# A change to a kernel

A Trainium2 kernel in raw Bass. Each change is traced through the code before it is run; then its result is given, and at the end why.

## The inputs

From the reference program:

~~~python
D_MODEL = 2048
BATCH = 1
SEQ = 512
DEPTH = 1
DEC_BATCH = 8
DEC_SEQ = 4
PAST_LEN = 4096
PAGE_SIZE = 128
MIX_A = D_MODEL // 2
MIX_B = D_MODEL - MIX_A
GDN_HEADS = 8
GDN_DK = MIX_A // GDN_HEADS
GDN_DV = MIX_A // GDN_HEADS
QK_W = GDN_HEADS * GDN_DK
QKV_W = 2 * QK_W + GDN_HEADS * GDN_DV
CONV_W = 4
CHUNK = 64
POOL_WINDOWS = (2, 4, 8, 16)
POOL_GROUPS = len(POOL_WINDOWS)
POOL_CH = MIX_B // POOL_GROUPS
POOL_BUF = max(POOL_WINDOWS) - 1
N_MEM = 256
X_HEADS = 4
X_HEAD_DIM = D_MODEL // X_HEADS
EPS = 1e-6
COL_ZA = QKV_W
COL_A = COL_ZA + GDN_HEADS * GDN_DV
COL_B = COL_A + GDN_HEADS
COL_U = COL_B + GDN_HEADS
COL_ZB = COL_U + MIX_B
IN_COLS = COL_ZB + MIX_B
kernel_name = "hymba_gdn_pool_memxattn_step"
_drawn_inputs = setup_inputs
def setup_inputs(seed: int = 0) -> dict:
    key = jax.random.key(seed)
    ks = jax.random.split(key, 26)
    f32 = jnp.float32
    n_l = DEPTH
    def nrm(k, shape, scale):
        return jax.random.normal(k, shape, f32) * scale
    def gain(k, shape):
        return 1.0 + 0.02 * jax.random.normal(k, shape, f32)
    dt = jnp.exp(jax.random.uniform(ks[11], (n_l, GDN_HEADS), f32, math.log(1e-3), math.log(1e-1)))
    dt_bias = dt + jnp.log(-jnp.expm1(-dt))
    a_log = jnp.log(jax.random.uniform(ks[12], (n_l, GDN_HEADS), f32, 1.0, 16.0))
    return {
        "x_prompt": nrm(ks[0], (BATCH, SEQ, D_MODEL), 1.0),
        "x_sample": nrm(ks[1], (DEC_BATCH, DEC_SEQ, D_MODEL), 1.0),
        "mem_prompt": nrm(ks[2], (BATCH, N_MEM, D_MODEL), 1.0),
        "cache_mem_k": nrm(ks[3], (n_l, DEC_BATCH, N_MEM, X_HEADS, X_HEAD_DIM), 1.0),
        "cache_mem_v": nrm(ks[4], (n_l, DEC_BATCH, N_MEM, X_HEADS, X_HEAD_DIM), 1.0),
        "state_delta": nrm(ks[5], (n_l, DEC_BATCH, GDN_HEADS, GDN_DK, GDN_DV), 0.1),
        "state_conv": nrm(ks[6], (n_l, DEC_BATCH, CONV_W - 1, QKV_W), 1.0),
        "state_pool": nrm(ks[7], (n_l, DEC_BATCH, POOL_BUF, MIX_B), 1.0),
        "norm_mix": gain(ks[8], (n_l, D_MODEL)),
        "w_in": nrm(ks[9], (n_l, D_MODEL, IN_COLS), D_MODEL ** -0.5),
        "conv_w": nrm(ks[10], (n_l, CONV_W, QKV_W), CONV_W ** -0.5),
        "a_log": a_log,
        "dt_bias": dt_bias,
        "gdn_norm": gain(ks[13], (n_l, GDN_DV)),
        "pool_w": nrm(ks[14], (n_l, POOL_GROUPS, POOL_CH, POOL_CH), POOL_CH ** -0.5),
        "pool_scale": gain(ks[15], (n_l, MIX_B)),
        "w_out": nrm(ks[16], (n_l, D_MODEL, D_MODEL), D_MODEL ** -0.5),
        "norm_mem": gain(ks[17], (n_l, D_MODEL)),
        "norm_cross": gain(ks[18], (n_l, D_MODEL)),
        "w_cq": nrm(ks[19], (n_l, D_MODEL, D_MODEL), D_MODEL ** -0.5),
        "w_ck": nrm(ks[20], (n_l, D_MODEL, D_MODEL), D_MODEL ** -0.5),
        "w_cv": nrm(ks[21], (n_l, D_MODEL, D_MODEL), D_MODEL ** -0.5),
        "w_co": nrm(ks[22], (n_l, D_MODEL, D_MODEL), D_MODEL ** -0.5),
        "norm_final": gain(ks[23], (D_MODEL,)),
    }
def setup_inputs(seed=0):
    import zlib
    import numpy as np
    out = dict(_drawn_inputs(seed))
    spreads = {}
    factors = {'gdn_norm': 7.543,
     'pool_scale': 8.0,
     'norm_mem': 2.824,
     'norm_cross': 8.0,
     'norm_final': 2.868}
    for name, (base, spread) in spreads.items():
        noise = np.random.default_rng([zlib.crc32(name.encode()), seed]).standard_normal(out[name].shape)
        drawn = base * np.exp(spread * noise) if base else spread * noise
        out[name] = jnp.asarray(drawn.astype(out[name].dtype))
    for name, factor in factors.items():
        out[name] = (out[name] * factor).astype(out[name].dtype)
    return out
~~~

## The kernel

This version passes the check below. Parts that the changes do not touch are left out, as marked.

~~~python
from contextlib import ExitStack
import numpy as np
import concourse.bass as bass
from concourse import mybir
F32 = mybir.dt.float32
F32R = mybir.dt.float32r
ALU = mybir.AluOpType
ACT = mybir.ActivationFunctionType
AX_X = mybir.AxisListType.X
P = 128
D = 2048
KT = D // P
SEQ = 512
NB, NT = 8, 4
NS = NB * NT
TOK = SEQ + NS
HALF = TOK // 2
HEADS = 8
# ... lines 19 to 34 left out
CSEG = 3 + NT
EXTN = 3 + SEQ + NB * CSEG
YN = EXTN - 3
USEG = BUF + NT
UN = BUF + SEQ + NB * USEG
NTILE = 128
C_ID, C_ONE, C_INCL, C_LEV = 0, 128, 256, 384
C_SUB = C_LEV + (LEVELS - L0) * P
# ... lines 43 to 49 stand in the diff
C_REQ = NCONST
NCONST_ALL = C_REQ + NB * NS
G_MIX, G_MEM, G_CROSS, G_FINAL, G_GDN, G_POOL = 0, 16, 32, 48, 64, 65
NGAIN = 73
NCONV = 4 * NQKV
def constants():
    c = np.zeros((P, NCONST_ALL), np.float32)
    j, i = np.arange(P)[:, None], np.arange(P)[None, :]
    def level(s, j, i):
        return (i // (2 * s) == j // (2 * s)) & ((i // s) % 2 == 1) & ((j // s) % 2 == 0)
    c[:, C_ID:C_ID + P] = np.eye(P)
# ... lines 61 to 64 left out
    c[:, C_SUB:C_SUB + P] = -1.0 * ((i // BLK == j // BLK) & (i > j))
    c[:, C_BLK:C_BLK + P] = i // BLK == j // BLK
    c[:, C_E16:C_E16 + BLK] = j % BLK == np.arange(BLK)[None, :]
# ... lines 68 to 74 stand in the diff
    c[:, C_LNQ] = -0.5 * np.log(P)
    c[:, C_REQ:] = (np.arange(NS)[None, :] // NT == np.arange(NB)[:, None]).reshape(1, NB * NS)
    return c
class Reused:
    def __init__(self, sem, left_at):
        self.sem, self.left_at = sem, left_at
    def at(self, v):
        return v + self.left_at
def build(nc, t):
    with ExitStack() as ctx:
        ARENA, ARENA_END = 16512, 229344
        def sem(name):
            return ctx.enter_context(nc.semaphore(name))
        def put(name, shape, dtype, at):
            return nc.alloc_sbuf_tensor_at(name, [P] + list(shape), dtype, offset=ARENA + 4 * at)
        def area(start, end):
            pos = [start]
            def take(name, shape, dtype=F32):
                n = int(np.prod(shape))
                o = put(name, shape, dtype, pos[0])
                pos[0] += -(-n // 8) * 8
                assert pos[0] <= end, (name, pos[0], end)
                return o
# ... lines 98 to 111 left out
        cst = keep("cst", [NCONST])
        gain = keep("gain", [NGAIN])
        convw = keep("convw", [4, 3, HEADS])
        cols = keep("cols", [4, 5, HEADS])
        stat = keep("stat", [16])
        M_W = keep.pos[0]
        M_HIMIX = M_END - KT * TOK
        M_DELTA = M_W + 3400
        M_ROWS = M_END - 576
        ident = cst[:, C_ID:C_ID + P]
        ones = cst[:, C_ONE:C_ONE + P]
        eps_col = cst[:, C_EPS:C_EPS + 1]
        pj = ctx.enter_context(nc.psum_tensor("pj", [P, 4, 512], F32))
        dk = ctx.enter_context(nc.psum_tensor("dk", [P, 4, 512], F32))
# ... lines 126 to 129 left out
        def at_least(eng, s, v):
            if not (isinstance(v, int) and v <= 0):
                if isinstance(s, Reused):
                    eng.wait_ge(s.sem, s.at(v))
                else:
                    eng.wait_ge(s, v)
# ... lines 136 to 165 left out
        def cast_high(act, stage, j, q):
# ... lines 167 to 172 left out
            act.activation(high[q % 2][:], raw[q][:], ACT.Copy).then_inc(hi_cast, 1)
# ... lines 174 to 206 left out
        take = area(M_W, M_END - 576)
# ... lines 208 to 262 left out
        def store_keys_turned(sp, j):
            sp.wait_ge(pj_read, 4 * j + 4)
            sp.dma_start(kT_d[bass.ds(4 * j, 4), :, :].rearrange("k p r -> p k r"), kts[:]).then_inc(kts_stored, 16)
        def store_k_or_v(sp, j, v):
            dst = (t["mem_v_prompt"] if v else t["mem_k_prompt"])[0, 0].rearrange("(m p) h d -> p m (h d)", p=P)
            sp.wait_ge(mst_ready, 4 * j + 4)
            sp.dma_start(dst[:, :, bass.ds((j - 4 if v else j) * 512, 512)], mst[:]).then_inc(mst_stored, 16)
        def sp_mem(sp):
            sp.dma_start(xin[0][:], t["mem_prompt"][0, 0:P, :]).then_inc(x_loaded, 16)
            sp.dma_start(cst[:], t["consts"][:, 0:NCONST]).then_inc(const_loaded, 16)
# ... lines 273 to 285 left out
            def group(j, v, x, store_v):
                for q in range(4):
# ... lines 288 to 292 left out
                    if q == 2 and x == "x":
# ... lines 294 to 297 left out
                        else:
                            sp.dma_start(xin[0][:], t["x_prompt"][0, bass.ds(j * P + P, P), :]).then_inc(x_loaded, 16)
# ... lines 300 to 313 left out
        def pe_mem(pe):
# ... lines 315 to 317 left out
            pe.transpose(dk[:, 3, P:P + NCONV], vrow[0:NCONV, 1, :], ident[0:NCONV, 0:NCONV]).then_inc(vec_turned, 1)
# ... lines 319 to 369 left out
        def act_mem(act):
# ... lines 371 to 377 left out
            def group(j, x, keys):
                rows = NS if x == "sample" else P
                for q in range(4):
# ... lines 381 to 390 left out
                    act.activation(kts[:, q, :], product(q, MEM), ACT.Copy).then_inc(pj_read, 1)
# ... lines 392 to 451 left out
        hc = low_area("hc", [4, 5])
# ... lines 453 to 455 left out
        take = area(M_DELTA, M_ROWS)
        kq = take("kq", [3, TOK])
        vs = take("vs", [TOK])
        gcb = take("gcb", [TOK])
        betab = take("betab", [TOK])
        dd = take("dd", [2, TOK])
        at_ = take("at", [CH, P])
        lt = take("lt", [CH, P])
# ... lines 464 to 472 stand in the diff
        zraw = take("zraw", [TOK])
        zs = take("zs", [TOK])
# ... lines 475 to 477 left out
        kds = take("kds", [P])
        rs_s = take("rs_s", [P])
        vns = take("vns", [P])
        mixo = put("mixo", [KT, TOK], F32, M_B)
# ... lines 482 to 486 left out
        ds_, dbs, lts, us, ats, rt, tmp, qs_, os_ = (smp[:, i, :] for i in range(9))
        incl = cst[:, C_INCL:C_INCL + P]
# ... lines 489 to 494 stand in the diff
         conv_step, conv_done) = (sem(n) for n in (
            "row_ready", "row_stored", "row_loaded", "s0_loaded", "hw_ready", "hc_ready", "ext_state", "ext_turned",
            "st_ready", "st_stored", "conv_step", "conv_done"))
        (qk_silu, vz_silu, sq_done, ssq_done, ln_done, rn_done, d_ready, d_exp, eg_ready, kq_normed, qg_ready,
         dmi_ready, db_ready, kk_done, at_ready, lt_ready, u_ready, kd_ready, v_turned, vb_ready) = (
            sem(n) for n in (
                "qk_silu", "vz_silu", "sq_done", "ssq_done", "ln_done", "rn_done", "d_ready", "d_exp", "eg_ready",
                "kq_normed", "qg_ready", "dmi_ready", "db_ready", "kk_done", "at_ready", "lt_ready",
                "u_ready", "kd_ready", "v_turned", "vb_ready"))
        tt_done, t_next = sem("tt_done"), sem("t_next")
        t0_done, t_ready, ltm_ready, p1_done, p1_ready, tu_done, u_next = (
# ... lines 506 to 511 stand in the diff
         rt_turned, rs_ready, vns_done, vns_ready, vx_ready, os_done, os_ready, s0_scaled, sup_done, s0_new,
         s0_stored) = (sem(n) for n in (
            "ks_done", "r_ready", "vn_done", "vn_ready", "so_done", "s_ready", "s_stored", "ksq_done", "qs_ready",
            "rt_step", "rt_ready", "rt_turned", "rs_ready", "vns_done", "vns_ready", "vx_ready", "os_done", "os_ready",
            "s0_scaled", "sup_done", "s0_new", "s0_stored"))
# ... lines 517 to 523 stand in the diff
        ab_raw = take("ab_raw", [KT, 16])
        ab_f = take("ab_f", [KT, 64])
        ab_hi = take("ab_hi", [KT, 64], F32R)
        ab_lo = take("ab_lo", [KT, 64], F32R)
        take = area(M_B, M_B + 10 * TOK)
        r_x, r_e, r_w, r_l, r_g, r_h = (take(f"r_{n}", [TOK]) for n in "xewlgh")
        r_beta, r_egl, r_nb = (take(f"r_{n}", [TOK]) for n in ("beta", "egl", "nb"))
        head_col = put("head_col", [4], F32, M_W + 8192 - 8)
        ab_loaded, ab_zero, ab_ready, ab_high, ab_low, ab_done, rowa, rowd, col_turned, cols_ready = (sem(n) for n in (
            "ab_loaded", "ab_zero", "ab_ready", "ab_high", "ab_low", "ab_done", "rowa", "rowd", "col_turned",
            "cols_ready"))
        H_ = slice(0, HEADS)
        def sp_rows(sp, q):
            if q is None:
                sp.wait_ge(x_turned, 48)
                sp.wait_ge(xts_stored, 80)
                with nc.allow_non_contiguous_dma(reason="16 columns"):
                    sp.dma_start(ab_raw[:], w_in[:, :, COL_A:COL_A + 16]).then_inc(ab_loaded, 16)
                    sp.dma_start(head_col[H_, 0:1], t["dt_bias"].rearrange("o h -> h o")).then_inc(ab_loaded, 16)
                    sp.dma_start(head_col[H_, 1:2], t["a_log"].rearrange("o h -> h o")).then_inc(ab_loaded, 16)
            if q == 3:
                sp.wait_ge(row_ready, 1)
                sp.dma_start(row_d[0], r_g[H_, :]).then_inc(row_stored, 16)
                sp.dma_start(row_d[1], r_beta[H_, :]).then_inc(row_stored, 16)
# ... lines 548 to 564 left out
        def act_rows(act, q):
# ... lines 566 to 570 left out
            if q == 0:
                act.wait_ge(ab_ready, 1)
                act.activation(ab_hi[:], ab_f[:], ACT.Copy).then_inc(ab_high, 1)
# ... lines 574 to 588 left out
        def dve_rows(dve, q):
# ... lines 590 to 596 left out
            if q == 1:
# ... lines 598 to 610 left out
                for s in (1, 2, 4, 8, 16, 32, 64, 128):
# ... lines 612 to 620 left out
                    if s < NT:
                        last = dve.tensor_tensor(b[:, :, s:NT], a[:, :, s:NT], a[:, :, 0:NT - s], ALU.add)
                    step(last)
                    src, dst = dst, src
                a, b = (r[H_, 0:SEQ].rearrange("p (c n) -> p c n", c=CH) for r in (r_g, r_egl))
                dve.tensor_tensor(b, a[:, :, P - 1:P].to_broadcast([HEADS, CH, P]), a, ALU.subtract)
                a, b = (r[H_, SEQ:TOK].rearrange("p (c n) -> p c n", c=NB) for r in (r_g, r_egl))
                step(dve.tensor_tensor(b, a[:, :, NT - 1:NT].to_broadcast([HEADS, NB, NT]), a, ALU.subtract))
                assert rd[0] == ROWD_GC
            if q == 2:
                dve.wait_ge(rowa, 9)
                dve.scalar_tensor_tensor(r_nb[H_, :], r_nb[H_, :], -1.0, r_beta[H_, :], ALU.mult, ALU.mult).then_inc(row_ready, 1)
# ... lines 633 to 639 stand in the diff
            pe.wait_ge(row_ready, 1)
# ... lines 641 to 647 stand in the diff
        def ext_sample(x):
            return x[:, 3 + SEQ:EXTN].rearrange("p (b s) -> p b s", b=NB)
        def pool_ext(pool, h, q):
# ... lines 651 to 655 left out
            pool.tensor_copy(ext_sample(ext)[:, :, 0:3], sct[:, q, bass.ds(h, 1), :, :]).then_inc(ext_state, 1)
# ... lines 657 to 661 left out
        def act_take(act, h, q):
            act.wait_ge(tile_done, 4 * (8 + h) + q + 1)
            if q == 3:
# ... lines 665 to 667 left out
                act.activation(halves(zraw[:]), product(q), ACT.Copy).then_inc(pj_read, 1)
# ... lines 669 to 673 left out
            act.activation(ext_sample(ext)[:, :, 3:CSEG],
                           pj[:, b + 1, SEQ - HALF:HALF].rearrange("p (b t) -> p b t", b=NB), ACT.Copy).then_inc(pj_read, 1)
        def pe_ext(h, q):
            def step(pe):
                pe.wait_ge(ecol_ready, 3 * h + q + 1)
                pe.transpose(pj[0:3, 2 * (q % 2), 0:P], ext[:, SEQ:SEQ + 3], ident)
                pe.transpose(pj[0:24, 2 * (q % 2), P:2 * P], ecol[:].rearrange("p b j -> p (b j)"), ident).then_inc(ext_turned, 1)
            return step
        def act_st(act, h, q):
# ... lines 683 to 685 left out
            act.activation(st[0:24, q, 1, :], pj[0:24, 2 * (q % 2), P:2 * P], ACT.Copy).then_inc(st_ready, 1)
# ... lines 687 to 691 left out
        def dve_conv(dve, h, q):
            if q == 0:
                at_least(dve, conv_done, 3 * h)
                dve.tensor_copy(hw[:], convw[:, :, :, bass.ds(h, 1)].rearrange("p j g o -> p j (g o)")).then_inc(hw_ready, 1)
# ... lines 696 to 701 left out
                dve.wait_ge(conv_step, 9 * h + 3 * q + j)
                a = dve.scalar_tensor_tensor(y, ext[:, j:j + YN], hw[:, j, q:q + 1], y, ALU.mult, ALU.add)
                a.then_inc(conv_step if j < 3 else conv_done, 1)
# ... lines 705 to 710 stand in the diff
                act.wait_ge(conv_done, 3 * n + 3)
                for y, o in ((yq[:, 0], kq[:, 1]), (yq[:, 1], kq[:, 0])):
                    act.activation(o[:, 0:SEQ], y[:, 0:SEQ], ACT.Silu)
                    a = act.activation(sample3(o), ext_sample(y)[:, :, 0:NT], ACT.Silu)
                a.then_inc(qk_silu, 1)
                act.wait_ge(qk_silu, n + 1)
                act.activation(SQ[:], kq[:, 0:2], ACT.Square).then_inc(sq_done, 1)
                act.activation(vs[:, 0:SEQ], yq[:, 2, 0:SEQ], ACT.Silu)
                act.activation(sample3(vs), ext_sample(yq[:, 2])[:, :, 0:NT], ACT.Silu)
# ... lines 720 to 729 left out
                act.activation(rn[:, TOK:2 * TOK], rn[:, TOK:2 * TOK], ACT.Exp, scale=-0.5,
                               bias=cst[:, C_LNQ:C_LNQ + 1]).then_inc(rn_done, 1)
                act.wait_ge(d_ready, n + 1)
                act.activation(dd[:, 0, 0:SEQ], dd[:, 0, 0:SEQ], ACT.Exp)
                act.activation(ds_[S_, :], ds_[S_, :], ACT.Exp).then_inc(d_exp, 1)
                act.activation(gcb[:], gcb[:], ACT.Exp).then_inc(eg_ready, 1)
# ... lines 736 to 738 left out
            if q == 2:
                cast()
                act.wait_ge(t0_done, n + 1)
                act.activation(tt_, dk[:, 0, :].rearrange("p (c n) -> p c n", c=CH), ACT.Copy).then_inc(t_ready, 1)
                for l in range(L0, LEVELS):
                    act.wait_ge(p1_done, NLEV * n + l - L0 + 1)
                    act.activation(p1, dk[:, 0, :].rearrange("p (c n) -> p c n", c=CH), ACT.Copy).then_inc(p1_ready, 1)
# ... lines 746 to 748 left out
            if q == 3:
                act.wait_ge(so_done, 4 * n + 4)
                act.wait_ge(vx_ready, n + 1)
# ... lines 752 to 762 left out
        def substitute(eng, n):
            for j in range(BLK - 1):
                eng.wait_ge(sub_step, NSUB * n + 2 * j + 1)
                eng.tensor_tensor(xt[:, :, j + 1:BLK], rep[:, :, j, j + 1:BLK],
                                  xs[:, :, j:j + 1].to_broadcast([P, CH + 1, BLK - 1 - j]), ALU.mult).then_inc(sub_step, 1)
                eng.wait_ge(sub_step, NSUB * n + 2 * j + 2)
                eng.tensor_tensor(xs[:, :, j + 1:BLK], xs[:, :, j + 1:BLK], xt[:, :, j + 1:BLK], ALU.add).then_inc(sub_step, 1)
        def start_columns(eng):
            eng.tensor_copy(xs[:], cst[:, C_E16:C_E16 + BLK].unsqueeze(1).to_broadcast([P, CH + 1, BLK])).then_inc(sub_step, 1)
        def dve_delta(dve, n, q, split, conv):
            if q == 0:
                split()
                conv()
# ... lines 776 to 782 stand in the diff
                    dve.tensor_scalar(d_[:, c, :], gcb[:, c * P:(c + 1) * P], hc[:, 0, c:c + 1], 0.0, ALU.subtract, ALU.min)
                dve.tensor_scalar(ds_[S_, :], gcb[S_, SEQ:TOK], hc[S_, 0, 4:5], 0.0, ALU.subtract, ALU.min).then_inc(d_ready, 1)
                dve.wait_ge(rn_done, n + 1)
                dve.tensor_tensor(kq[:, 0:2].rearrange("p r n -> p (r n)"), kq[:, 0:2].rearrange("p r n -> p (r n)"), rn,
# ... lines 787 to 789 left out
                dve.tensor_tensor(kq[:, 2], kq[:, 1], gcb[:], ALU.mult).then_inc(qg_ready, 1)
            if q == 1:
# ... lines 792 to 795 left out
                dve.tensor_tensor(lts[S_, :], dk[S_, 2, 0:NS], dbs[S_, :], ALU.mult).then_inc(lt_ready, 1)
                dve.wait_ge(lt_ready, n + 1)
                dve.tensor_tensor(uu, lt[:], per_chunk(cst[:, C_SUB:C_SUB + P]), ALU.mult)
                dve.tensor_tensor(us[S_, :], lts[S_, :], cst[S_, C_SSUB:C_SSUB + NS], ALU.mult).then_inc(masked, 1)
                dve.wait_ge(masked, n + 1)
                dve.tensor_reduce(comp[:, 0:CH, :], uu.rearrange("p c (a i) -> p c i a", i=BLK), AX_X, ALU.add)
                dve.tensor_reduce(comp[S_, CH, :], us[S_, :].rearrange("p (a i) -> p i a", i=BLK), AX_X, ALU.add).then_inc(comp_ready, 1)
                dve.wait_ge(comp_ready, n + 1)
                dve.tensor_tensor(own_row[:], comp[:].unsqueeze(2).to_broadcast([P, CH + 1, BLK, BLK]),
                                  cst[:, C_E16:C_E16 + BLK].unsqueeze(1).unsqueeze(3).to_broadcast([P, CH + 1, BLK, BLK]),
                                  ALU.mult).then_inc(own_ready, 1)
                dve.wait_ge(dmi_ready, n + 1)
                dve.tensor_tensor(at_[:], kk[:, :, P:2 * P], d_, ALU.mult)
# ... lines 809 to 815 stand in the diff
                substitute(dve, n)
                spread(dve, n)
                dve.wait_ge(v_turned, n + 1)
                dve.tensor_tensor(vb, dk[:, 3, :].rearrange("p (c n) -> p c n", c=CH),
                                  hc[:, 1, 0:4].unsqueeze(2).to_broadcast([P, CH, P]), ALU.mult).then_inc(vb_ready, 1)
# ... lines 821 to 832 left out
            if q == 3:
                for c in range(CH):
                    if c > 0:
                        dve.wait_ge(ks_done, 3 * n + c)
                        dve.scalar_tensor_tensor(rr[:], dk[:, 0, 0:P], hc[:, 3, c:c + 1], vb[:, c, :], ALU.mult,
# ... lines 838 to 844 left out
                    if c == 2:
                        dve.wait_ge(rt_turned, n + 1)
# ... lines 847 to 853 stand in the diff
                        split()
                    else:
                        dve.scalar_tensor_tensor(sst[:, c % 2, :], sst[:, (c + 1) % 2, :], gcb[:, c * P + P - 1:c * P + P],
# ... lines 857 to 860 left out
                dve.tensor_tensor(os_, qs_, dk[:, 2, P:P + NS], ALU.add).then_inc(os_ready, 1)
# ... lines 862 to 867 left out
                o = mixo[:, bass.ds(n, 1), :].rearrange("p o n -> p (o n)")
                dve.scalar_tensor_tensor(o[:, 0:SEQ], dk[:, 3, :], g, rno[:, 0:SEQ], ALU.mult, ALU.mult)
                dve.scalar_tensor_tensor(o[:, SEQ:TOK], os_, g, rno[:, SEQ:TOK], ALU.mult, ALU.mult).then_inc(oa_done, 1)
        def spread(dve, n):
            dve.wait_ge(sub_step, NSUB * n + NSUB)
            dve.tensor_tensor(uu.rearrange("p c (a i) -> p c a i", i=BLK), xs[:, 0:CH, :].unsqueeze(2).to_broadcast([P, CH, P // BLK, BLK]),
                              by_block(cst[:, C_BLK:C_BLK + P]).unsqueeze(1).to_broadcast([P, CH, P // BLK, BLK]), ALU.mult)
# ... lines 875 to 884 stand in the diff
            dve.tensor_tensor(rt, tmp, betab[:, SEQ:TOK], ALU.mult).then_inc(rt_ready, 1)
        def pool_delta(pool, n, q, old, last=lambda: None):
            if q != 2:
                last()
            if q == 0:
# ... lines 890 to 892 left out
                pool.tensor_tensor(db_, d_, betab[:, 0:SEQ].rearrange("p (c n) -> p c n", c=CH), ALU.mult)
                pool.tensor_tensor(dbs[S_, :], ds_[S_, :], betab[S_, SEQ:TOK], ALU.mult).then_inc(db_ready, 1)
# ... lines 895 to 900 stand in the diff
                pool.tensor_tensor(ltm[:], lt[:], per_chunk(lev(L0)), ALU.mult).then_inc(ltm_ready, 1)
                old()
            if q == 2:
                at_least(pool, p1_done, NLEV * n + 1)
                pool.tensor_tensor(ltm[:], lt[:], per_chunk(lev(L0 + 1)), ALU.mult).then_inc(ltm_ready, 1)
                last()
                at_least(pool, p1_done, NLEV * n + 2)
# ... lines 908 to 920 stand in the diff
            chunk = lambda x, c: x[:, c * P:(c + 1) * P]
            def norms(pe):
# ... lines 923 to 925 left out
                for i in range(4):
                    mm = pe.matmul(dk[:, i, 0:HALF], ones, SQ[:, i // 2, (i % 2) * HALF:(i % 2 + 1) * HALF], start=True, stop=True)
                mm.then_inc(ssq_done, 1)
            def gram(pe):
                pe.wait_ge(kq_normed, n + 1)
                for c in range(CH):
                    pe.matmul(dk[:, c // 2, (c % 2) * 256:(c % 2) * 256 + 256].rearrange("p (r n) -> p r n", r=2),
                              chunk(kq[:, 0], c), kq[:, 0:2, c * P:(c + 1) * P], start=True, stop=True)
# ... lines 934 to 939 stand in the diff
            def replicate(pe):
                pe.wait_ge(own_ready, n + 1)
                pe.wait_ge(at_ready, n + 1)
                pe.wait_ge(kd_ready, n + 1)
                blk = cst[:, C_BLK:C_BLK + P]
# ... lines 945 to 947 left out
            def turn_v(pe):
                pe.wait_ge(kd_ready, n + 1)
# ... lines 950 to 982 left out
            def state_k(c):
                def step(pe):
                    pe.wait_ge(s_ready, 4 * n + c)
                    pe.matmul(dk[:, 0, 0:P], chunk(kq[:, 0], c), sst[:, (c + 1) % 2, :], start=True, stop=True).then_inc(ks_done, 1)
                return step
            def v_new(c):
                def step(pe):
                    if c == 0:
                        pe.wait_ge(u_next, NLEV * n + NLEV)
                        pe.wait_ge(vb_ready, n + 1)
                        pe.wait_ge(qg_ready, n + 1)
                        pe.wait_ge(at_ready, n + 1)
                    else:
                        pe.wait_ge(r_ready, 3 * n + c)
                    pe.matmul(dk[:, 1, 0:P], uu[:, c, :], vb[:, 0, :] if c == 0 else rr[:], start=True, stop=True).then_inc(vn_done, 1)
                return step
            def state_o(c):
                def step(pe):
                    pe.wait_ge(vn_ready, 4 * n + c + 1)
                    if c == 1:
                        pe.wait_ge(rt_step, 2 * n + 1)
                    if c == 2:
                        pe.wait_ge(rs_ready, n + 1)
                    pe.matmul(dk[:, 2, 0:P], kd[:, c, :], vn[:], start=True, stop=True)
                    if c > 0:
                        pe.matmul(chunk(dk[:, 3], c), sst[:, (c + 1) % 2, :], chunk(kq[:, 2], c), start=True, stop=False)
                    pe.matmul(chunk(dk[:, 3], c), vn[:], at_[:, c, :], start=(c == 0), stop=True).then_inc(so_done, 1)
                return step
# ... lines 1011 to 1026 stand in the diff
                pe.matmul(dk[:, 2, P:P + NS], vns[S_, :], ats[S_, :], start=True, stop=True).then_inc(os_done, 1)
# ... lines 1028 to 1035 stand in the diff
                pe.wait_ge(s0_new, n + 1)
                for b in range(2):
# ... lines 1038 to 1049 stand in the diff
        def delta_steps(n):
            steps = [{}, {}, {}, {}]
            for (q, k), f in zip(PLACE, pe_delta(n)):
                steps[q].setdefault(k, []).append(f)
            return steps
        def sp_delta(sp, n, q):
            if q == 0:
# ... lines 1057 to 1059 left out
                for i, o in enumerate((gcb, betab)):
                    sp.dma_start(o[:], row_d[i, bass.ds(n, 1), :].to_broadcast([P, TOK])).then_inc(row_loaded, 16)
                at_least(sp, s0_stored, 16 * n)
                sp.dma_start(s0[:], t["state_delta"][0, :, bass.ds(n, 1), :, :].rearrange("b o k v -> k (b o) v")).then_inc(s0_loaded, 16)
        def sp_delta_out(sp, n):
            sp.wait_ge(s_ready, 4 * n + 4)
            sp.dma_start(t["delta_prompt"][0, 0, bass.ds(n, 1), :, :].rearrange("o k v -> k (o v)"), sst[:, 1, :]).then_inc(s_stored, 16)
            sp.wait_ge(s0_new, n + 1)
            sp.dma_start(t["delta_sample"][0, :, bass.ds(n, 1), :, :].rearrange("b o k v -> k (b o) v"), s0[:]).then_inc(s0_stored, 16)
# ... lines 1069 to 1162 left out
        take = area(M_W, M_DELTA)
# ... lines 1164 to 1167 left out
        take = area(M_DELTA, M_HIMIX)
        pw = take("pw", [2, 2, P])
        take = area(M_ROWS, M_END)
# ... lines 1171 to 1181 left out
        def sp_pool(sp):
            def body(g):
                first = is_first(g)
                for q in range(4):
# ... lines 1186 to 1188 left out
                    if q == 0:
                        if first:
                            sp.dma_start(t["pool_sample"][0, :, 0:BUF - NT, :], t["state_pool"][0, :, NT:BUF, :]).then_inc(old_rows, 16)
                            sp.wait_ge(ext_state, 24)
                        at_least(sp, spool_turned, 2 * g)
                        sp.dma_start(spool[0:NB * BUF, :], t["state_pool"].rearrange("o b j n -> (o b j) n")[:, bass.ds(g * 256, 256)]).then_inc(spool_loaded, 16)
# ... lines 1195 to 1207 left out
        def sp_ust(sp, g, i):
# ... lines 1209 to 1211 left out
            for b in range(NB):
                sp.dma_start(t["pool_sample"][0, b, BUF - NT:BUF, c], ust[NT * b:NT * b + NT, 1, :]).then_inc(ust_stored, 16)
        def act_pool(act):
            def body(g):
                first = is_first(g)
                for q in range(4):
# ... lines 1218 to 1250 left out
                    act.activation(u_sample(ux)[:, :, 0:BUF],
                                   pj[:, b, HALF:HALF + NB * BUF].rearrange("p (b j) -> p b j", b=NB), ACT.Copy).then_inc(pj_read, 1)
            for g in range(NG):
                body(g)
        def act_ust(act, g, i):
# ... lines 1256 to 1258 left out
            act.activation(ust[0:NS, 1, :], pj[0:NS, 2 * i, P:2 * P], ACT.Copy).then_inc(ust_ready, 1)
        MIX_PARTS = ((0, 4), (4, 8), (8, 14), (14, 16))
        def mix_take_high(act, m):
# ... lines 1262 to 1268 left out
            act.activation(mix_hi[:, a:b, :], mixo[:, a:b, :], ACT.Copy).then_inc(mix_high, 1)
# ... lines 1270 to 1273 left out
        def dve_windows(dve, g, i):
# ... lines 1275 to 1288 left out
            dve.tensor_tensor(other[:, 0:16], src[:, BUF:BUF + 16], cst[:, C_INV + 16 * g:C_INV + 16 * g + 16], ALU.mult).then_inc(win_step, 1)
# ... lines 1290 to 1336 left out
        def pe_ux(g, i):
            def step(pe):
                pe.wait_ge(ucol_ready, 2 * g + i + 1)
                pe.transpose(pj[0:BUF, 2 * i, 0:P], ux[:, SEQ:SEQ + BUF], ident)
                pe.transpose(pj[0:NS, 2 * i, P:2 * P], ucol[:], ident).then_inc(ux_turned, 1)
# ... lines 1342 to 1355 left out
        def pe_pool(pe):
            def body(g):
# ... lines 1358 to 1363 left out
                for q in range(4):
# ... lines 1365 to 1369 left out
                    if q >= 2:
                        pe.wait_ge(spool_loaded, 16 * g + 16)
                        pe.wait_ge(pj_read, w - 1)
                        pe.transpose(pj[:, 2 * (q % 2), HALF:HALF + NB * BUF], spool[0:NB * BUF, (q - 2) * P:(q - 1) * P],
                                     ident[0:NB * BUF, 0:NB * BUF]).then_inc(spool_turned, 1)
# ... lines 1375 to 1378 left out
        take = area(M_W, M_HIMIX)
# ... lines 1380 to 1387 left out
        def sp_residual(sp, stage, j, q):
# ... lines 1389 to 1392 left out
            sp.dma_start(xr[q % 2][:], src[bass.ds(4 * j + q, 1), :, :].rearrange("k p n -> p (k n)")).then_inc(xr_loaded[q % 2], 16)
# ... lines 1394 to 1415 left out
        def act_out(act):
            def body(j):
                for q in range(4):
# ... lines 1419 to 1424 left out
                    act.activation(a_hi[:, bass.ds(i, 1), :].rearrange("p o n -> p (o n)"), x2[q % 2][:], ACT.Copy,
                                   scale=gain[:, bass.ds(G_CROSS + i, 1)]).then_inc(h_high, 1)
# ... lines 1427 to 1528 left out
        def act_cq(act):
            def body(j):
                for q in range(4):
# ... lines 1532 to 1538 left out
                    act.activation(halves(qx[:, bass.ds(4 * j + q, 1), :].rearrange("p o n -> p (o n)")), product(q),
                                   ACT.Copy).then_inc(pj_read, 1)
# ... lines 1541 to 1568 left out
        def token_sums(pe, first):
# ... lines 1570 to 1572 left out
            if first:
                pe.matmul(dk[:, 1, 0:NS], ones, acc[:, SEQ:TOK], start=True, stop=True).then_inc(sums_done, 1)
            else:
                pe.matmul(dk[S_, 0, 4:5], acc[:, SEQ:TOK], ones[:, 0:1], start=True, stop=True).then_inc(sums_done, 1)
# ... lines 1577 to 1585 left out
        take = area(M_W, M_END - 64 - 2 * NB * NS)
# ... lines 1587 to 1720 left out
        def probabilities(dve, b):
            at_least(dve, sv_done, b - 3)
            dve.tensor_tensor(pmb[b % 4][:].rearrange("p m h n -> p (m h) n"), prt[:].rearrange("p m h n -> p (m h) n"),
                              own[:, b:b + 1, :].to_broadcast([P, 2 * XH, NS]), ALU.mult).then_inc(pm_ready.sem, 1)
        def take_keys(eng, b, mine):
            at_least(eng, sk_done, b - 1)
            for h in range(XH):
# ... lines 1728 to 1732 left out
                else:
                    eng.activation(o, i, ACT.Copy).then_inc(kct_a.sem, 1)
# ... lines 1735 to 1809 left out
        def act_attention(act):
# ... lines 1811 to 1824 left out
            act.activation(prt[:].rearrange("p m h n -> p (m h n)"), pj[:, 1, 0:MEM], ACT.Copy).then_inc(prt_ready.sem, 1)
            for h in range(XH):
                act.wait_ge(p_turned.sem, p_turned.at(h + 1))
                at_least(act, cx_done, 4 * h)
                act.activation(ptb[:, 0, :], scp(h)[:, 0, :], ACT.Copy).then_inc(ptb_a.sem, 1)
                if h + 1 < XH:
                    exps(h + 1)
                else:
                    act.wait_ge(sv_done.sem, sv_done.at(8))
                    act.activation(svr[:], pj[:, 0, :], ACT.Copy).then_inc(svr_a.sem, 1)
                    cast_high(act, "co", 0, 0)
                for d in range(DT):
                    if h + 1 == XH and d == 2:
                        act.wait_ge(svr_turned.sem, svr_turned.at(1))
                        act.activation(by_head(a_hi), svt, ACT.Copy).then_inc(sv_high.sem, 1)
                    act.wait_ge(cx_done.sem, cx_done.at(4 * h + d + 1))
                    act.activation(a_hi[:, DT * h + d, 0:SEQ], pj[:, 2 + d % 2, :], ACT.Copy).then_inc(cx_high.sem, 1)
        def dve_attention(dve):
# ... lines 1843 to 1856 left out
            def over_sums(h):
# ... lines 1858 to 1860 left out
                dve.tensor_tensor(prb[:], prb[:], m4[:, 0:4].unsqueeze(2).to_broadcast([P, 4, MEM]), ALU.mult).then_inc(prb_ready.sem, 1)
# ... lines 1862 to 1892 left out
        take = area(M_W + 6 * TOK + 64, M_END - 64)
# ... lines 1894 to 1925 left out
        def act_co(act):
            def body(j):
                for q in range(4):
# ... lines 1929 to 1931 left out
                    act.activation(xg[:, bass.ds(i, 1), :].rearrange("p o n -> p (o n)"), x2[q % 2][:], ACT.Copy,
                                   scale=gain[:, bass.ds(G_FINAL + i, 1)]).then_inc(xg_ready, 1)
# ... lines 1934 to 1941 left out
            act.activation(rs3[S_, 4:5], dk[S_, 0, 4:5], ACT.Sqrt, scale=1.0 / D, bias=eps_col[S_, :]).then_inc(root3.sem, 1)
# ... lines 1943 to 1950 left out
        def dve_co(dve):
# ... lines 1952 to 1966 left out
            dve.reciprocal(rs3[S_, 4:5], rs3[S_, 4:5]).then_inc(rs3_ready.sem, 1)
# ... lines 1968 to 2062 left out
~~~

## The check

Each version is built for the chip and then run in the instruction-level simulator with its race detector on. The run must end, and the outputs must be finite and agree with the reference within bounds. A version can fail by a data race, a semaphore race, a deadlock, NaN or inf, wrong values, a read of memory that it has not written, or a refusal by the build. The simulator fills memory that was never written with NaN and refuses most reads of bytes that still belong to an earlier tile. The race detector takes semaphore waits and drains, with what follows from them, as order. Queue order serves between TensorE's matmuls and transposes, except in the row-tile case below; on another engine it does not order a compute instruction's write after an earlier compute instruction's read, whatever the distance. It also counts as data races, when nothing orders them, two engines on one PSUM bank and 32-partition quadrant, reads included; two matmuls from different row tiles of one tiling mode into one bank and quadrant; and two Pool instructions in which different Q7 cores both read or both write the same 16 partitions, the cores being counted from each operand's start partition. A wait on an engine's compute instruction covers its earlier compute instructions. Most reads of SBUF or PSUM bytes last written under another tensor's name are refused, padding included.

## Change 1, to the kernel above

~~~diff
--- before.py
+++ after.py
@@ -43,7 +43,8 @@
 C_BLK, C_E16 = C_SUB + P, C_SUB + 2 * P
 C_SINCL = C_E16 + BLK
 C_SSUB, C_BM = C_SINCL + 32, C_SINCL + 64
-C_INV = C_BM + NB
+C_SEL = C_BM + NB // 2
+C_INV = C_SEL + NS
 C_EPS = C_INV + NG * 16
 C_LNQ = C_EPS + 1
 NCONST = C_EPS + 2
@@ -68,7 +69,10 @@
     j, i = j[:NS], i[:, :NS]
     c[:NS, C_SINCL:C_SINCL + NS] = (i // NT == j // NT) & (i >= j)
     c[:NS, C_SSUB:C_SSUB + NS] = -1.0 * ((i // NT == j // NT) & (i > j))
-    c[:NS, C_BM:C_BM + NB] = j // NT == np.arange(NB)[None, :]
+    p = np.arange(2 * NS)[:, None]
+    c[:2 * NS, C_BM:C_BM + NB // 2] = p % NS // NT == p // NS * 4 + np.arange(NB // 2)[None, :]
+    p = np.arange(P)[:, None]
+    c[:, C_SEL:C_SEL + NS] = (p % NS == i[:, :NS]) & (p // NS == i[:, :NS] % 16 // NT)
     for g, w in enumerate(WINDOWS):
         c[:, C_INV + 16 * g:C_INV + 16 * g + 16] = 1.0 / np.minimum(w, np.arange(16) + 1)
     c[:, C_EPS] = EPS
@@ -464,9 +468,11 @@
         ltm = take("ltm", [CH, P])
         x1 = take("x1", [3, CH, P])
         own_row = put("own_row", [CH + 1, BLK, BLK], F32, take.pos[0] - 2 * CH * P)
+        ksv = put("ksv", [2, P], F32, take.pos[0])
         take("rep_end", [BLK * (CH + 1) * BLK - 2 * CH * P])
         vbk = take("vbk", [2 * TOK])
         smp = take("smp", [9, NS])
+        kqs = take("kqs", [2, NS])
         SQ = put("sq", [2, TOK], F32, M_DELTA + 8 * TOK + 3 * CH * P)
         take = area(M_B + 10 * TOK, M_B + 16 * TOK)
         s0 = take("s0", [NB, P])
@@ -489,6 +495,7 @@
         lev = lambda l: cst[:, C_LEV + (l - L0) * P:C_LEV + (l - L0 + 1) * P]
         by_block = lambda x: x.rearrange("p (a i) -> p a i", i=BLK)
         S_ = slice(0, NS)
+        S2 = slice(0, 2 * NS)
         def per_chunk(x):
             return x.unsqueeze(1).to_broadcast([P, CH, P])
         (row_ready, row_stored, row_loaded, s0_loaded, hw_ready, hc_ready, ext_state, ext_turned, st_ready, st_stored,
@@ -506,6 +513,7 @@
             sem(n) for n in ("t0_done", "t_ready", "ltm_ready", "p1_done", "p1_ready", "tu_done", "u_next"))
         masked, comp_ready, own_ready, rep_done, sub_step = (
             sem(n) for n in ("masked", "comp_ready", "own_ready", "rep_done", "sub_step"))
+        ks_taken, kqs_ready = sem("ks_taken"), sem("kqs_ready")
         NLEV = LEVELS - L0
         NSUB = 2 * (BLK - 1) + 1
         (ks_done, r_ready, vn_done, vn_ready, so_done, s_ready, s_stored, ksq_done, qs_ready, rt_step, rt_ready,
@@ -517,7 +525,7 @@
         o_squared, osum_done, oln_done, rno_ready, rz_ready, oa_done = (sem(n) for n in (
             "o_squared", "osum_done", "oln_done", "rno_ready", "rz_ready", "oa_done"))
         sqo, rno = dd[:, 0, :], dd[:, 1, :]
-        vx = put("vx", [NB, P], F32, M_DELTA + 6 * TOK)
+        vx = put("vx", [NB // 2, P], F32, M_DELTA + 6 * TOK)
         def sample3(x):
             return x[:, SEQ:TOK].rearrange("p (b t) -> p b t", b=NB)
         take = area(M_W + 4096, M_W + 8192)
@@ -633,7 +641,7 @@
             if q == 3:
                 dve.wait_ge(col_turned, 1)
                 dve.tensor_copy(cols[:, :, 0:4, :], dk[:, 2, 0:128].rearrange("p (q b h) -> p q b h", q=4, b=4))
-                dve.tensor_copy(cols[S_, :, 4, :], dk[S_, 2, 128:160].rearrange("p (q h) -> p q h", q=4)).then_inc(cols_ready, 1)
+                dve.tensor_copy(cols[S2, :, 4, :], dk[S2, 2, 128:160].rearrange("p (q h) -> p q h", q=4)).then_inc(cols_ready, 1)
         rd = [0]
         ROWD_GC = 18
         def pe_cols(pe):
@@ -641,7 +649,8 @@
             for i, r in enumerate((r_g, r_beta, r_egl, r_nb)):
                 for b in range(4):
                     pe.transpose(dk[:, 2, i * 32 + b * 8:i * 32 + b * 8 + 8], r[H_, b * P:(b + 1) * P], ident[H_, H_])
-                mm = pe.transpose(dk[S_, 2, 128 + i * 8:136 + i * 8], r[H_, SEQ:TOK], ident[H_, H_])
+                pe.transpose(dk[S_, 2, 128 + i * 8:136 + i * 8], r[H_, SEQ:TOK], ident[H_, H_])
+                mm = pe.matmul(dk[NS:2 * NS, 2, 128 + i * 8:136 + i * 8], r[H_, SEQ:TOK], ident[H_, H_], start=True, stop=True)
             mm.then_inc(col_turned, 1)
         def ext_prompt(x):
             return x[:, 3:3 + SEQ]
@@ -705,6 +714,8 @@
         def act_delta(act, n, q, cast, rows, late_take=lambda: None):
             if q == 3:
                 cast()
+                act.wait_ge(ksq_done, 2 * n + 1)
+                act.activation(ksv[:].rearrange("p g n -> p (g n)"), dk[:, 2, 256:512], ACT.Copy).then_inc(ks_taken, 1)
                 rows()
             if q == 0:
                 at_least(act, so_done, 4 * n)
@@ -776,7 +787,7 @@
                 at_least(dve, oa_done, n)
                 dve.wait_ge(cols_ready, 1)
                 dve.tensor_copy(hc[:, :, 0:4], cols[:, :, 0:4, bass.ds(n, 1)].rearrange("p q b o -> p q (b o)"))
-                dve.tensor_copy(hc[S_, :, 4:5], cols[S_, :, 4, bass.ds(n, 1)]).then_inc(hc_ready, 1)
+                dve.tensor_copy(hc[S2, :, 4:5], cols[S2, :, 4, bass.ds(n, 1)]).then_inc(hc_ready, 1)
                 dve.wait_ge(hc_ready, n + 1)
                 dve.wait_ge(row_loaded, 32 * n + 32)
                 for c in range(CH):
@@ -809,7 +820,7 @@
                 dve.tensor_tensor(ats[S_, :], dk[S_, 2, NS:2 * NS], ds_[S_, :], ALU.mult).then_inc(at_ready, 1)
                 dve.tensor_tensor(kd, dk[:, 3, :].rearrange("p (c n) -> p c n", c=CH),
                                   hc[:, 2, 0:4].unsqueeze(2).to_broadcast([P, CH, P]), ALU.mult)
-                dve.tensor_scalar(kds[S_, :], dk[S_, 2, P:2 * P], hc[S_, 2, 4:5], None, ALU.mult).then_inc(kd_ready, 1)
+                dve.tensor_scalar(kds[S2, :], dk[S2, 2, P:2 * P], hc[S2, 2, 4:5], None, ALU.mult).then_inc(kd_ready, 1)
                 start_columns(dve)
                 split()
                 dve.wait_ge(rep_done, n + 1)
@@ -847,7 +858,7 @@
                         dve.tensor_copy(rs_s[S_, :], dk[S_, 2, P:2 * P]).then_inc(rs_ready, 1)
                     if c == 3:
                         dve.wait_ge(vns_done, n + 1)
-                        dve.tensor_copy(vns[S_, :], dk[S_, 0, P:2 * P]).then_inc(vns_ready, 1)
+                        dve.tensor_copy(vns[S2, :], dk[S2, 0, P:2 * P]).then_inc(vns_ready, 1)
                     dve.wait_ge(so_done, 4 * n + c + 1)
                     if c == 0:
                         dve.tensor_copy(sst[:, 0, :], dk[:, 2, 0:P]).then_inc(s_ready, 1)
@@ -875,10 +886,11 @@
             dve.tensor_tensor(by_block(us[S_, :]), xs[S_, CH, :].unsqueeze(1).to_broadcast([NS, NS // BLK, BLK]),
                               by_block(cst[S_, C_BLK:C_BLK + NS]), ALU.mult).then_inc(u_ready, 1)
         def sample_r(dve, n):
-            dve.wait_ge(ksq_done, n + 1)
-            ks = dk[:, 2, 256:320].rearrange("p (b r t) -> p b r t", b=NB, r=2)
-            dve.tensor_tensor(tmp.rearrange("p (b t) -> p b t", b=NB), ks[:, :, 0, :], sample3(gcb[:]), ALU.mult)
-            dve.tensor_copy(qs_.rearrange("p (b t) -> p b t", b=NB), ks[:, :, 1, :]).then_inc(rt_step, 1)
+            dve.wait_ge(ksq_done, 2 * n + 2)
+            ks = dk[:, 2, 256:320].rearrange("p (g r n) -> p g r n", g=2, r=2)
+            by_half = lambda x: x.rearrange("p (g n) -> p g n", g=2)
+            dve.tensor_tensor(by_half(tmp), ks[:, :, 0, :], by_half(gcb[:, SEQ:TOK]), ALU.mult)
+            dve.tensor_copy(by_half(qs_), ks[:, :, 1, :]).then_inc(rt_step, 1)
             dve.wait_ge(rt_step, 2 * n + 1)
             dve.tensor_tensor(tmp, vs[:, SEQ:TOK], tmp, ALU.subtract).then_inc(rt_step, 1)
             dve.wait_ge(rt_step, 2 * n + 2)
@@ -895,6 +907,11 @@
                 pool.wait_ge(db_ready, n + 1)
                 pool.tensor_tensor(d_, d_, per_chunk(incl), ALU.mult)
                 pool.tensor_tensor(ds_[S_, :], ds_[S_, :], cst[S_, C_SINCL:C_SINCL + NS], ALU.mult).then_inc(dmi_ready, 1)
+                pool.wait_ge(qg_ready, n + 1)
+                at_least(pool, ksq_done, 2 * n)
+                pool.tensor_tensor(kqs[:].rearrange("p g (r n) -> p r g n", r=2),
+                                   kq[:, 0:3:2, SEQ:TOK].rearrange("p r (g n) -> p r g n", g=2),
+                                   ones[:, 0:2 * NS].rearrange("p (r g n) -> p r g n", r=2, g=2), ALU.mult).then_inc(kqs_ready, 1)
             if q == 1:
                 pool.wait_ge(lt_ready, n + 1)
                 at_least(pool, p1_done, NLEV * n + 0)
@@ -908,13 +925,14 @@
                 pool.tensor_tensor(ltm[:], lt[:], per_chunk(lev(L0 + 2)), ALU.mult).then_inc(ltm_ready, 1)
                 old()
             if q == 3:
-                pool.wait_ge(ksq_done, n + 1)
+                pool.wait_ge(ksq_done, 2 * n + 1)
                 pool.wait_ge(s0_loaded, 16 * n + 16)
                 pool.tensor_tensor(s0[:], s0[:], sample3(gcb[:])[:, :, NT - 1:NT].to_broadcast([P, NB, P]),
                                    ALU.mult).then_inc(s0_scaled, 1)
                 pool.wait_ge(vns_ready, n + 1)
-                pool.tensor_tensor(vx[S_, :, :], vns[S_, :].unsqueeze(1).to_broadcast([NS, NB, P]),
-                                   cst[S_, C_BM:C_BM + NB].unsqueeze(2).to_broadcast([NS, NB, P]), ALU.mult).then_inc(vx_ready, 1)
+                pool.tensor_tensor(vx[S2, :, :], vns[S2, :].unsqueeze(1).to_broadcast([2 * NS, NB // 2, P]),
+                                   cst[S2, C_BM:C_BM + NB // 2].unsqueeze(2).to_broadcast([2 * NS, NB // 2, P]),
+                                   ALU.mult).then_inc(vx_ready, 1)
                 pool.wait_ge(rno_ready, n + 1)
                 pool.tensor_tensor(rno, rno, zs[:], ALU.mult).then_inc(rz_ready, 1)
         def pe_delta(n):
@@ -934,6 +952,7 @@
                 pe.matmul(dk[S_, 2, 0:2 * NS].rearrange("p (r n) -> p r n", r=2), kq[:, 0, SEQ:TOK], kq[:, 0:2, SEQ:TOK],
                           start=True, stop=True)
                 pe.transpose(dk[S_, 2, P:2 * P], kq[:, 0, SEQ:TOK], ident)
+                pe.matmul(dk[NS:2 * NS, 2, P:2 * P], kq[:, 0, SEQ:TOK], ident, start=True, stop=True)
                 for c in range(CH):
                     mm = pe.transpose(chunk(dk[:, 3], c), chunk(kq[:, 0], c), ident)
                 mm.then_inc(kk_done, 1)
@@ -1011,16 +1030,26 @@
             def sample_ks(pe):
                 pe.wait_ge(s0_loaded, 16 * n + 16)
                 pe.wait_ge(s_ready, 4 * n + 1)
+                pe.wait_ge(kqs_ready, n + 1)
                 for b in range(NB):
-                    mm = pe.matmul(dk[:, 2, 256 + 8 * b:264 + 8 * b].rearrange("p (r t) -> p r t", r=2), s0[:, b, :],
-                                   kq[:, 0:3:2, SEQ + NT * b:SEQ + NT * (b + 1)], start=True, stop=True)
+                    g, a = b // 4, b % 4
+                    mm = pe.matmul(dk[a * NS:(a + 1) * NS, 2, 256 + P * g:256 + P * g + P],
+                                   kqs[:, g, :], s0[:, b, :], start=True, stop=True)
+                mm.then_inc(ksq_done, 1)
+            def sample_pick(pe):
+                pe.wait_ge(ks_taken, n + 1)
+                for g in range(2):
+                    mm = pe.matmul(dk[:, 2, 256 + NS * g:256 + NS * g + NS], ksv[:, g, :], cst[:, C_SEL:C_SEL + NS],
+                                   start=True, stop=True)
                 mm.then_inc(ksq_done, 1)
             def sample_turn(pe):
                 pe.wait_ge(rt_ready, n + 1)
                 pe.wait_ge(s_ready, 4 * n + 2)
                 pe.transpose(dk[S_, 2, P:2 * P], rt, ident).then_inc(rt_turned, 1)
             def sample_v(pe):
-                pe.matmul(dk[S_, 0, P:2 * P], us[S_, :], rs_s[S_, :], start=True, stop=True).then_inc(vns_done, 1)
+                for d in range(2):
+                    mm = pe.matmul(dk[d * NS:(d + 1) * NS, 0, P:2 * P], us[S_, :], rs_s[S_, :], start=True, stop=True)
+                mm.then_inc(vns_done, 1)
             def sample_o(pe):
                 pe.wait_ge(vns_ready, n + 1)
                 pe.wait_ge(s_ready, 4 * n + 4)
@@ -1028,8 +1057,8 @@
             def sample_s(pe):
                 pe.wait_ge(vx_ready, n + 1)
                 for r in range(2):
-                    mm = pe.matmul(dk[:, r, :], kds[S_, :], vx[S_, 4 * r:4 * r + 4, :].rearrange("p b n -> p (b n)"),
-                                   start=True, stop=True)
+                    half = slice(r * NS, (r + 1) * NS)
+                    mm = pe.matmul(dk[:, r, :], kds[half, :], vx[half, :, :].rearrange("p b n -> p (b n)"), start=True, stop=True)
                 mm.then_inc(sup_done, 1)
             def o_norm(pe):
                 pe.wait_ge(o_squared, n + 1)
@@ -1038,12 +1067,12 @@
                     mm = pe.matmul(dk[:, b, 0:HALF], ones, sqo[:, b * HALF:(b + 1) * HALF], start=True, stop=True)
                 mm.then_inc(osum_done, 1)
             return [norms, gram, replicate, turn_u, turn_v] + [f(l) for l in range(L0, LEVELS) for f in (level_p, level_u)] + [
-                v_new(0), state_o(0), sample_ks, state_k(1), v_new(1), state_o(1), state_k(2), sample_turn, v_new(2),
+                v_new(0), state_o(0), sample_ks, state_k(1), v_new(1), sample_pick, state_o(1), state_k(2), sample_turn, v_new(2),
                 state_o(2), state_k(3), v_new(3), sample_v, state_o(3), sample_o, sample_s, o_norm]
         PLACE = [
             (0, 6), (1, 0), (1, 10), (2, 4), (1, 13),
             (2, 6), (2, 8), (2, 9), (2, 11), (2, 12), (2, 14),
-            (3, 0), (3, 1), (3, 2), (3, 2), (3, 4), (3, 5), (3, 6), (3, 6), (3, 7),
+            (3, 0), (3, 1), (3, 2), (3, 2), (3, 4), (3, 4), (3, 5), (3, 6), (3, 6), (3, 7),
             (3, 8), (3, 9), (3, 10), (3, 10), (3, 11), (3, 12), (3, 12), (3, 15),
         ]
         EXT_AT = {1: 8, 2: 12, 3: 4}
~~~

### Trace

1. Hunks in order.
 - Constants: `C_BM` shrinks to 4 columns, `C_SEL` adds 32, and `C_INV` and later constants move by 28.
 - Tables: `C_BM` is filled on 64 partitions and `C_SEL` on 128.
 - SBUF: `ksv` [2,128] goes at the offset of `rep_end`, and `kqs` [2,32] follows `smp`. There is a slice `S2`. Semaphores `ks_taken` and `kqs_ready` are new.
 - `vx` becomes [4,128].
 - `cols`, `hc`, `kds` and `vns` are written on 64 partitions. `pe_cols`, `gram` and `sample_v` write a second copy at PSUM partitions 32:64.
 - `act_delta` q 3 copies bank 2, columns 256:512, to `ksv`.
 - `sample_r` waits `2 * n + 2` and reads in (g r n) order.
 - Pool builds `kqs` in q 0. Its q 3 waits `2 * n + 1` and builds the half-size `vx`.
 - `sample_ks` is reshaped, `sample_pick` is new, `sample_s` uses halves, and `PLACE` gains an entry.

2. Is the algebra right? `kqs[:, g, r*16+m]` holds row r (k, or q times decay) of sample token 16g+m. For b=0, g=0, a=0 the output is partitions 0:32, columns 256:384. For b=5, g=1, a=1 it is partitions 32:64, columns 384:512. For b=7 it is 96:128, 384:512. Eight writes therefore cover all 128 partitions by 256 columns once. Batch 4g+a owns rows with m//4 == a. `C_SEL` is 1 where p%32 == column and p//32 == column%16//4, which picks exactly that row. The pick writes `256+32g+(r*16+m)`, and `"p (g r n) -> p g r n"` reads the same order. Finite values outside the selection are multiplied by zero.

3. State update. `C_BM` on partition p is p%32//4 == (p//32)*4 + b'. Partition 0 selects b'=0. Partition 31 belongs to batch 7 but lies in half 0, so it selects none. Partition 48 has 48%32//4 = 4, so it selects b'=0 of half 1. `sample_s` r=1 contracts partitions 32:64 and yields batches 4..7 in bank 1, 512 columns. The values agree with the old layout.

4. Do the duplicates have their inputs? `cols[S2, :, 4, :]` reads 128:160 on 64 partitions, and `pe_cols` writes both quadrants for i=0..3, with `col_turned` on the last. `kds[S2, :]` reads `dk[S2, 2, P:2*P]`, written by the transpose and the identity matmul before `kk_done`. `vns[S2, :]` reads both `sample_v` outputs, with the increment on d=1. Per the Trainium skill's tensor engine page, matmuls complete in program order, so that one increment covers both.

5. Are the operands legal? Output starts 0, 32, 64 and 96 are column tiles. `kds[half]` and `vx[half]` both start at 32, so the row tiles agree. Each output stays in one bank. The Pool operands are SBUF and start at partition 0, so each core keeps its own partitions. The Pool views have three free dimensions.

6. Could row tiles clash? `sample_s` r=0 uses row tile 0 into bank 0, and r=1 uses row tile 1 into bank 1. The `sample_v` pair uses row tile 0 only. `sample_ks` and `sample_pick` contract all 128 rows. No shared bank and quadrant turns up.

7. Does `start=True` harm an open sum? As the Trainium skill's PSUM page has it, the clear covers only its own bank and written quadrants. The open pair in `state_o` is in bank 3, while the new matmuls go to banks 0, 1 and 2. Each new matmul is complete in itself.

8. Bank 2 at head n. `sample_ks` waits `s_ready, 4 * n + 1`, so the DVE copy of `dk[:, 2, 0:P]` is over. ACT reads after `ksq_done, 2 * n + 1`. PE meanwhile does `state_k(1)` in bank 0 and `v_new(1)` in bank 1, and the pick waits `ks_taken, n + 1`. DVE reads after `2 * n + 2`. `state_o(1)` waits `rt_step, 2 * n + 1`, incremented after both reads. No two engines meet in the bank.

9. Semaphore counts. `ksq_done` gets 2 per head: values 1, 2 for n=0; 7, 8 for n=3; 15, 16 for n=7. All increments come from PE, and the second needs ACT's copy. `ks_taken` and `kqs_ready` get one per head. Counts agree.

10. `kqs` hazards. Its sources are `kq[:, 0]` and `kq[:, 2]`, final at `qg_ready, n + 1`, which Pool waits. Overwriting `kqs` waits `ksq_done, 2 * n`. Could ACT overwrite `kq` for the next head while Pool still reads? ACT's `so_done, 4 * n` lies after the previous `sample_ks`, which waited `kqs_ready`. Ordered.

11. `ksv` bytes. `BLK` is 16 (three levels 16, 32, 64), so `own_row` has 1280 words and its last 256 are `rep_end`, exactly 2*128. `replicate` precedes `sample_ks` on PE, so ACT's write follows that read. The next `own_row` write is on DVE after `ksq_done, 2 * n + 2`, past the pick's read of `ksv`, and it rewrites all of `own_row`. `ksv` itself is fully written before its read. Closed for the printed names; where `xs` and `xt` lie is left out.

12. `vx` over `dd`: 512 words on 64 partitions, inside `dd[:, 0, :]`. The old form covered more columns on 32 partitions. The accesses of `dd` span partitions as whole instructions. ACT's wait before writing `sqo` is in omitted lines; the printed `vx_ready` wait is unchanged, and both `vx` reads remain under `sup_done`.

13. Deadlock on DVE? `sample_pick` now comes after `v_new(1)`, which waits `r_ready, 3 * n + 1`. If `sample_r` ran on DVE before `rr`, the two would lock. The c > 0 branch opens with the `ks_done` wait and `rr`, and the call must be in lines 838 to 844 or thereabouts, behind `rr`. `state_o(1)` follows the pick, so the pick does not wait on itself.

14. Deadlock on ACT? It now blocks after `cast()` and before `rows()`. `sample_ks` at (3, 2) needs `v_new(0)`, `state_o(0)` and the c = 0 part on DVE. ACT's share of those was issued in q 2, and the DVE `split()` needs the cast already issued. The contents of `rows()` are left out, but the extension transpose sits at position 4, later than 2. Pool's new `qg_ready` wait ends q 0, after `last()` and `dmi_ready`. Printed DVE work up to `qg_ready` needs no later Pool item.

15. `PLACE`: 5 + 6 + 10 + 8 = 29 entries, and the step list also has 29. The pick lands on (3, 4), `state_o(1)` on (3, 5).

16. Space. The delta area uses 9120 words, 64 more, and the kept constants push it 28 words further. `M_END` and the start of `keep` are left out, so the total cannot be formed. The growth is under 400 bytes per partition.

17. Weighing. No fault follows from the printed lines. The riskiest new access is ACT's read of bank 2 into reused bytes, closed by `pe.wait_ge(ks_taken, n + 1)` and DVE's `ksq_done, 2 * n + 2`. What stays open is the omitted call position of `sample_r`, the contents of `rows()`, where `xs` and `xt` lie, ACT's wait before writing `sqo`, and the space. The forecast is a pass.

Verdict before the run: it passes the check (chance of passing: 80 in 100).

### Result

The version passed the check. It also gave the right result on a Trainium2 chip.

## Why change 1 passed

A near version was refused by the build:

~~~text
AssertionError: matmul: the stationary operand (lhsT) lowers to [[1632, 128], [1088, 2], [1, 16]], which must be a [K, M] pattern with exactly one free dimension (got 3 dims including the partition dim); slice or rearrange lhsT so its free dims merge (the compiler back end: "RHS AP can only have one free dimension")
  line 1093, in loop_heads: body(1)
  line 1183, in body: multiply(pe, "head", h, q, tokens(a_hi), tokens(a_lo), TOK, steps[q])
  line 199, in multiply: step(pe)
  line 1029, in sample_ks: mm = pe.matmul(dk[a * NS:(a + 1) * NS, 2, 256 + P * g:256 + P * g + P],
~~~

From that version to this one (the hunks that bear on the fault; 2 others are left out):

~~~diff
--- before.py
+++ after.py
@@ -473,4 +473,5 @@
         vbk = take("vbk", [2 * TOK])
         smp = take("smp", [9, NS])
+        kqs = take("kqs", [2, NS])
         SQ = put("sq", [2, TOK], F32, M_DELTA + 8 * TOK + 3 * CH * P)
         take = area(M_B + 10 * TOK, M_B + 16 * TOK)
@@ -513,5 +514,5 @@
         masked, comp_ready, own_ready, rep_done, sub_step = (
             sem(n) for n in ("masked", "comp_ready", "own_ready", "rep_done", "sub_step"))
-        ks_taken = sem("ks_taken")
+        ks_taken, kqs_ready = sem("ks_taken"), sem("kqs_ready")
         NLEV = LEVELS - L0
         NSUB = 2 * (BLK - 1) + 1
@@ -907,4 +908,9 @@
                 pool.tensor_tensor(d_, d_, per_chunk(incl), ALU.mult)
                 pool.tensor_tensor(ds_[S_, :], ds_[S_, :], cst[S_, C_SINCL:C_SINCL + NS], ALU.mult).then_inc(dmi_ready, 1)
+                pool.wait_ge(qg_ready, n + 1)
+                at_least(pool, ksq_done, 2 * n)
+                pool.tensor_tensor(kqs[:].rearrange("p g (r n) -> p r g n", r=2),
+                                   kq[:, 0:3:2, SEQ:TOK].rearrange("p r (g n) -> p r g n", g=2),
+                                   ones[:, 0:2 * NS].rearrange("p (r g n) -> p r g n", r=2, g=2), ALU.mult).then_inc(kqs_ready, 1)
             if q == 1:
                 pool.wait_ge(lt_ready, n + 1)
@@ -1025,8 +1031,9 @@
                 pe.wait_ge(s0_loaded, 16 * n + 16)
                 pe.wait_ge(s_ready, 4 * n + 1)
+                pe.wait_ge(kqs_ready, n + 1)
                 for b in range(NB):
                     g, a = b // 4, b % 4
                     mm = pe.matmul(dk[a * NS:(a + 1) * NS, 2, 256 + P * g:256 + P * g + P],
-                                   kq[:, 0:3:2, SEQ + 16 * g:SEQ + 16 * g + 16], s0[:, b, :], start=True, stop=True)
+                                   kqs[:, g, :], s0[:, b, :], start=True, stop=True)
                 mm.then_inc(ksq_done, 1)
             def sample_pick(pe):
~~~

The easiest place to break was the stationary operand of `sample_ks`. It needs 32 columns drawn from two rows of `kq`: 16 of k and 16 of decayed q.

The near version passed `kq[:, 0:3:2, SEQ + 16 * g:SEQ + 16 * g + 16]` directly. The message shows it lowering to `[[1632, 128], [1088, 2], [1, 16]]`. The two rows lie 2 * 544 = 1088 elements apart, so the free dims of 2 and 16 cannot merge. The deciding rule comes from the message: lhsT must have "exactly one free dimension".

This version gathers the columns first. Pool writes `kqs[:].rearrange("p g (r n) -> p r g n", r=2)`, and the matmul takes `kqs[:, g, :]`, 32 adjacent words. `ksv[:, g, :]` in `sample_pick` is likewise one run.

The gather is ordered by `pool.wait_ge(qg_ready, n + 1)` for its sources, `at_least(pool, ksq_done, 2 * n)` for the previous head's readers, and `pe.wait_ge(kqs_ready, n + 1)` before use.

Change 1 also adds a matmul against `ident` beside a transpose in each of `pe_cols` and `gram`; both transposes stay. The message names only `sample_ks`, and two hunks between the near version and this one are left out, so nothing printed shows whether those lines differed. The passing version's chip run was right.

The trace in hindsight. The forecast was right. Steps 8 to 11 carried it, with order and bytes closed by real waits. Step 5, "Are the operands legal?", tested partitions and banks and counted the Pool views' dims, but never the free dims of lhsT, the rule that the near version's message reports. Its "three free dimensions" fits only the views of the `kqs` gather; the `vx` views have two, which does no harm.

Another number is false. Step 16: "the kept constants push it 28 words further". `NCONST` grows by 28, but `take` rounds to 8, so the shift must be 24 or 32. With four pool groups it goes from 1178 to 1206, rounded 1184 to 1208, which is 24. The bound of 400 bytes stands.

Steps 11, 12, 13, 14 and 16 leaned partly on left-out lines. The pass settles the space and the absence of a deadlock, and found no race there.

To carry over. When a change swaps which matmul operand is stationary, lower the new lhsT to its steps and counts and check that its free dims merge into one; if a gather copy is added for that, check its source wait, its reuse wait and the reader's wait.
